# A change to a kernel

A Trainium2 kernel in raw Bass. Each change is traced through the code before it is run; then its result is given, and at the end why.

## The inputs

From the reference program:

~~~python
D_MODEL = 2048
BATCH = 1
SEQ = 256
DEPTH = 1
DEC_BATCH = 8
DEC_SEQ = 1
PAST_LEN = 2048
PAGE_SIZE = 128
A_GROUPS = 8
A_GROUP_DIM = D_MODEL // 16
A_WIDTH = A_GROUPS * A_GROUP_DIM
CHUNK = 128
B_HEADS = 8
B_HEAD_K = 128
B_HEAD_V = D_MODEL // 16
B_KW = B_HEADS * B_HEAD_K
B_VW = B_HEADS * B_HEAD_V
HGRN_CHUNK = 64
N_EXPERTS = 16
N_EXPERT_GROUPS = 4
EXPERTS_PER_GROUP = N_EXPERTS // N_EXPERT_GROUPS
TOP_K = 2
D_FF = D_MODEL // 2
ALPHA = (2.0 * DEPTH) ** 0.25
BETA = (8.0 * DEPTH) ** -0.25
LN_EPS = 1e-5
IN_COLS = 2 * A_WIDTH + 2 * B_KW + 2 * B_VW + 2 * D_MODEL
kernel_name = "hybrid_sgu_hgrn2_grouped_moe_deepnorm_step"
_drawn_inputs = setup_inputs
def setup_inputs(seed: int = 0) -> dict:
    key = jax.random.key(seed)
    ks = jax.random.split(key, 24)
    f32 = jnp.float32
    def nrm(k, shape, scale):
        return scale * jax.random.normal(k, shape, f32)
    return {
        "x_prompt": nrm(ks[0], (BATCH, SEQ, D_MODEL), 1.0),
        "x_sample": nrm(ks[1], (DEC_BATCH, DEC_SEQ, D_MODEL), 1.0),
        "state_hgrn": nrm(ks[2], (DEPTH, DEC_BATCH, B_HEADS, B_HEAD_K, B_HEAD_V), 0.5),
        "w_in": nrm(ks[3], (DEPTH, D_MODEL, IN_COLS), D_MODEL ** -0.5),
        "sgu_ln_g": 1.0 + nrm(ks[4], (DEPTH, A_WIDTH), 0.02),
        "sgu_ln_b": nrm(ks[5], (DEPTH, A_WIDTH), 0.02),
        "w_s": nrm(ks[6], (DEPTH, A_GROUPS, CHUNK, CHUNK), CHUNK ** -0.5),
        "b_s": 1.0 + nrm(ks[7], (DEPTH, A_GROUPS, CHUNK), 0.1),
        "lb_logits": nrm(ks[8], (DEPTH, B_KW), 0.5),
        "hgrn_norm_g": 1.0 + nrm(ks[9], (DEPTH, B_VW), 0.02),
        "w_out_a": nrm(ks[10], (DEPTH, A_WIDTH, D_MODEL), BETA * A_WIDTH ** -0.5),
        "w_out_b": nrm(ks[11], (DEPTH, B_VW, D_MODEL), BETA * B_VW ** -0.5),
        "w_o": nrm(ks[12], (DEPTH, D_MODEL, D_MODEL), BETA * D_MODEL ** -0.5),
        "ln1_g": 1.0 + nrm(ks[13], (DEPTH, D_MODEL), 0.02),
        "ln1_b": nrm(ks[14], (DEPTH, D_MODEL), 0.02),
        "router_w": nrm(ks[15], (D_MODEL, N_EXPERTS), D_MODEL ** -0.5),
        "router_b": nrm(ks[16], (N_EXPERTS,), 0.01),
        "w_gate": nrm(ks[17], (DEPTH, N_EXPERTS, D_MODEL, D_FF), D_MODEL ** -0.5),
        "w_up": nrm(ks[18], (DEPTH, N_EXPERTS, D_MODEL, D_FF), D_MODEL ** -0.5),
        "w_down": nrm(ks[19], (DEPTH, N_EXPERTS, D_FF, D_MODEL), BETA * D_FF ** -0.5),
        "ln2_g": 1.0 + nrm(ks[20], (DEPTH, D_MODEL), 0.02),
        "ln2_b": nrm(ks[21], (DEPTH, D_MODEL), 0.02),
    }
def setup_inputs(seed=0):
    import zlib
    import numpy as np
    out = dict(_drawn_inputs(seed))
    spreads = {}
    factors = {'sgu_ln_g': 22.142,
     'sgu_ln_b': 21.312,
     'hgrn_norm_g': 23.339,
     'ln2_g': 23.55,
     'ln2_b': 22.71,
     'router_b': 2.805,
     'b_s': 4.107}
    for name, (base, spread) in spreads.items():
        noise = np.random.default_rng([zlib.crc32(name.encode()), seed]).standard_normal(out[name].shape)
        drawn = base * np.exp(spread * noise) if base else spread * noise
        out[name] = __import__('jax').numpy.asarray(drawn.astype(out[name].dtype))
    for name, factor in factors.items():
        out[name] = (out[name] * factor).astype(out[name].dtype)
    return out
~~~

## The kernel

This version passes the check below. Parts that the changes do not touch are left out, as marked.

~~~python
from contextlib import ExitStack
import numpy as np
import concourse.bass as bass
from concourse import mybir
F32 = mybir.dt.float32
F32R = mybir.dt.float32r
I32 = mybir.dt.int32
ALU = mybir.AluOpType
ACT = mybir.ActivationFunctionType
AX = mybir.AxisListType
P = 128
D = 2048
NP_ = 256
NS = 8
T = NP_ + NS
KD = D // P
H = 8
W = H * P
FF = D // 2
E = 16
EG = 4
G4 = E // EG
CAP = 64
NOV = (2 * T) // CAP
NOVP = NOV // 2
NPAIR = E // 2
NITEM = E + NOV + 2
ALPHA = 2.0 ** 0.25
EPS = 1e-5
SLOT = 4096
FAR = 8192.0
TINY = 1e-30
GROUPS = [("f", 24, 8), ("q", 16, 8), ("i", 32, 8), ("v", 8, 8), ("g", 40, 8), ("u", 0, 8), ("ga", 48, 16), ("gb", 64, 16)]
N_IN = 80
N_OUT = 32
Q_OUT = N_OUT // 2
QUANTA = N_IN + Q_OUT + KD
QW = KD * P
UNITS = 24
# ... lines 40 to 46 stand in the diff
N_SC = 9
WARM_UP = 15
CUTS = (0, 2, 4, 6, 8, 10, 13, 16)
CHUNKS = len(CUTS) - 1
KEEP_WARM = 20
FIRST = 3
BLK = 32
NEAR = 6
def start_of(name):
    n = 0
    for g, _, k in GROUPS:
        if g == name:
            return n
        n += k
    raise KeyError(name)
TILE_COL = [first + j for _, first, tiles in GROUPS for j in range(tiles)]
def tiles_done(q):
    return q + 1 if q < N_IN else N_IN + 2 * (q - N_IN + 1) if q < N_IN + Q_OUT else q + 1 + Q_OUT
def build(nc, x_t, w_in, ws_t, w00, b_s, lng, lnb, lbl, normg, state, woa, wob, wo, ln1g, ln1b, rw, rb,
          wg, wu, wd, ln2g, ln2b, y, st_p, st_s, v_s):
    with ExitStack() as ctx:
        def sem(name):
            return ctx.enter_context(nc.semaphore(name))
        HT = H * T
        where = [16512]
        def place(name, shape):
            words = int(np.prod(shape[1:]))
            t = nc.alloc_sbuf_tensor_at(name, shape, F32, offset=where[0])
            at_byte = where[0]
            where[0] += (words * 4 + 31) // 32 * 32
            return t, at_byte
        def parts(name, shape, at_byte):
            return nc.alloc_sbuf_tensor_at(name, shape, F32R, offset=at_byte)
# ... lines 80 to 86 left out
        def ring_slot(s):
            return low[:, s, :] if s < 4 else high[:, s - 4, :]
        def by_block(slot):
            return slot.rearrange("p (k n) -> p k n", k=8)
        def slot_of(m):
            return m % 8
# ... lines 93 to 189 left out
        before = reg_qg[:, 2 * D:2 * D + P]
# ... lines 191 to 252 left out
        def halves(buf, h, side):
            return buf[:, :, 0:NP_].rearrange("p k (b w x) -> p k b w x", w=2, x=h)[:, :, :, side, :]
        def packed(h, side):
            if h < 32:
                return halves(z, h, side)
            return z[:, :, P * side:P * side + P].rearrange("p k (b x) -> p k b x", x=h)
        def total(buf, h, side):
            return halves(buf, h, side)[:, :, :, h - 1:h].broadcast_to([P, H, NP_ // (2 * h), h])
        psum = [ctx.enter_context(nc.psum_tensor(f"bank{b}", [P, 512], F32)) for b in range(8)]
        x_in = [sem(f"x_in{q}") for q in range(CHUNKS - 1)]; side_in = sem("side_in"); par_in = sem("par_in"); ws_ready = sem("ws_ready"); ln1_in = sem("ln1_in"); router_in = sem("router_in")
        landed = [sem(f"landed{s}") for s in range(8)]; both_landed = x_in[1:5]
        w_used = sem("w_used"); once_in = {7: sem("once_in7"), 9: sem("once_in9")}
        x_in.append(once_in[7])
        first_in = [sem(f"first_in{c}") for c in range(CHUNKS - 1)] + [once_in[9]]; first_hi = sem("first_hi"); first_lo = sem("first_lo")
        raw_in = [sem(f"raw_in{s}") for s in range(4)]; hi_ready = sem("hi_ready"); lo_ready = sem("lo_ready")
        xh_ready = sem("xh_ready"); xl_ready = sem("xl_ready"); yh_ready = sem("yh_ready"); yl_ready = sem("yl_ready")
        m_sum = sem("m_sum"); mh_ready = sem("mh_ready"); ml_ready = sem("ml_ready"); x_again_in = sem("x_again_in")
        consts = sem("consts"); warm = sem("warm"); pool_chain = sem("pool_chain")
        gemm = sem("gemm"); act_evac = sem("act_evac"); dve_evac = sem("dve_evac")
        lb_exp = sem("lb_exp"); lb_sub = sem("lb_sub")
        f_ready = sem("f_ready"); logf = sem("logf"); k_ready = sem("k_ready")
        i_tr = sem("i_tr"); i_ev = sem("i_ev"); v_tr = sem("v_tr"); v_ev = sem("v_ev")
        lvl_exp = sem("lvl_exp"); lvl_z = sem("lvl_z"); lvl_mm = sem("lvl_mm"); lvl_cp = sem("lvl_cp"); lvl_up = sem("lvl_up")
        kf_tr = sem("kf_tr"); kf_ev = sem("kf_ev"); st_mm = sem("st_mm"); st_ev = sem("st_ev")
        v_out = sem("v_out"); vb_in = [sem(f"vb_in{a}") for a in range(2)]; s0_in = [sem(f"s0_in{a}") for a in range(4)]
        half_stats = sem("half_stats"); s_new = sem("s_new"); s_q = sem("s_q"); s_qe = sem("s_qe"); s_o = sem("s_o"); s_oe = sem("s_oe"); s_out = [sem(f"s_out{a}") for a in range(4)]
        o_mm = sem("o_mm"); o_ev = sem("o_ev"); vs_tr = sem("vs_tr"); sgu_mm = sem("sgu_mm"); sgu_ev = sem("sgu_ev")
        v_ln = sem("v_ln"); v_ln_var = sem("v_ln_var"); v_std = sem("v_std")
        o_sq = sem("o_sq"); n_mm = sem("n_mm"); n_std = sem("n_std")
        upper_free = sem("upper_free"); outs = sem("outs"); vs_out = sem("vs_out")
        h_tr = sem("h_tr"); h_ev = sem("h_ev"); l_var = sem("l_var"); l_std = sem("l_std"); l_shift = sem("l_shift"); x1_ready = sem("x1_ready"); res_mm = sem("res_mm"); res_ev = sem("res_ev")
        rw_ready = sem("rw_ready"); sums_mm = sem("sums_mm"); sums_ready = sem("sums_ready"); raw_mm = sem("raw_mm"); raw_ev = sem("raw_ev"); lg_mm = sem("lg_mm"); r_max = sem("r_max"); r_exp = sem("r_exp")
        sel_ready = sem("sel_ready"); rank_mm = sem("rank_mm"); count_mm = sem("count_mm"); plan_ready = sem("plan_ready")
        picked = sem("picked"); g_mm = sem("g_mm"); g_ev = sem("g_ev")
# ... lines 287 to 293 stand in the diff
        LEVEL_AT = [I0 + 4, V0 + 1, V0 + 5, V0 + 10, V0 + 15, V0 + 18, V0 + 21, V0 + 24]
        KFIN_AT, STATE_AT = GA0 + 2, GA0 + 4
        SAMPLE_AT = STATE_AT + 1
        PROD_AT = SAMPLE_AT + 2
        OUT_AT = PROD_AT + 2
        assert PROD_AT + H <= GB0
        SGU_AT = OUT_AT + H - 1
        NORM_AT = SGU_AT + 4
        SUMS_AT = 8
        Y_AT = NORM_AT + 6
        block = ctx.enter_context(nc.Block())
        @block.sync
        def _(sp):
            for c in range(CHUNKS):
                col = TILE_COL[0] * P
                sp.dma_start(first_raw[:, CUTS[c]:CUTS[c + 1], :], w_in[P * CUTS[c]:P * CUTS[c + 1], col:col + FIRST * P].rearrange("(k p) n -> p k n", p=P)).then_inc(first_in[c], 16)
            def two_units(experts, m):
                a, part, q = UNIT_ORDER[m]
                rows = (FF if part == 2 else D) // 2
                return (wg, wu, wd)[part][experts[a], (q // 2) * rows:(q // 2 + 1) * rows, :].rearrange("(p k) n -> p (k n)", p=P)
            def weights(experts, m):
                at_col = SLOT * (UNIT_ORDER[m][2] % 2)
                return two_units(experts, m)[:, at_col:at_col + SLOT]
            def first_unit(m):
                sp.dma_start(ring_slot(first_slot(m)), weights((0, 1), m)).then_inc(landed[first_slot(m)], 16)
            def once_unit(m):
                sp.dma_start(once[m], weights((0, 1), m)).then_inc(once_in[m], 16)
            for q in range(FIRST, QUANTA):
                if q >= FIRST + 2:
                    sp.wait_ge(gemm, max(FIRST, tiles_done(q - 4)))
                if q < N_IN:
                    col = TILE_COL[q] * P
                    src, kk = w_in[:, col:col + P], KD
                elif q < N_IN + Q_OUT:
                    j = (q - N_IN) // 2
                    src, kk = (woa, wob)[(q - N_IN) % 2][:, 2 * P * j:2 * P * (j + 1)], H
                else:
                    j = q - N_IN - Q_OUT
                    src, kk = wo[:, P * j:P * (j + 1)], KD
                dst, src = raw_of(q).rearrange("p (k n) -> p k n", k=kk), src.rearrange("(k p) n -> p k n", p=P)
                if q == FIRST:
                    sp.dma_start(dst[:, 0:KD // 2, :], src[:, 0:KD // 2, :]).then_inc(half_raw, 16)
                    sp.dma_start(dst[:, KD // 2:KD, :], src[:, KD // 2:KD, :]).then_inc(raw_in[q % 4], 16)
                else:
                    sp.dma_start(dst, src).then_inc(raw_in[q % 4], 16)
                if q == N_IN + 8:
                    sp.dma_start(xt[:, :, :], x_t.rearrange("(k p) t -> p k t", p=P)).then_inc(x_again_in, 16)
                j = q - N_IN - Q_OUT
                if j >= 4 and j % 2 == 0 and j <= 12:
                    sp.wait_ge(gemm, N_IN + N_OUT)
                    first_unit((0, 2, 3, 4, 5)[j // 2 - 2])
            for done, m in ((KD - 2, 6), (KD - 1, 8), (KD, 1)):
                sp.wait_ge(gemm, N_IN + N_OUT + done)
                first_unit(m)
            sp.wait_ge(raw_mm, 1)
            once_unit(7)
            once_unit(9)
            def expert_pair(i, experts, first=False, last=False):
                for m in range(ONCE, SINGLES) if first else ():
                    back = 10 if m < ONCE + 7 else 9 if m < ONCE + 8 else 8
                    s = refill_slot(m)
                    sp.wait_ge(w_used, W_FREE + m - back + 1)
                    sp.dma_start(ring_slot(s), weights(experts, m)).then_inc(landed[s], 16)
                for m in range(SINGLES if first else 0, LAST_SINGLE if last else UNITS, 2):
                    s = slot_of(m)
                    if m in ALONE:
                        for one in ALONE:
                            sp.wait_ge(w_used, i * UNITS + (W_FREE + one - 7))
                            sp.dma_start(ring_slot(slot_of(one)), weights(experts, one)).then_inc(landed[slot_of(one)], 16)
                        continue
                    sp.wait_ge(w_used, i * UNITS + (W_FREE + m - 6))
                    sp.dma_start(two_slots(s), two_units(experts, m)).then_inc(both_landed[s // 2], 16)
                for m in range(LAST_SINGLE, UNITS - 4) if last else ():
                    sp.wait_ge(w_used, i * UNITS + (W_FREE + m - 7))
                    sp.dma_start(ring_slot(slot_of(m)), weights(experts, m)).then_inc(landed[slot_of(m)], 16)
                for m in range(UNITS - 4, UNITS) if last else ():
                    s, q = slot_of(m), m % 4
                    sp.wait_ge(w_used, i * UNITS + (W_FREE + m - 7))
                    src = wd[experts[1], :, 512 * q:512 * q + 512].rearrange("(k p) n -> p k n", p=P)
                    if m < UNITS - 1:
# ... lines 374 to 380 stand in the diff
            expert_pair(NPAIR - 1, (E - 2, E - 1), last=True)
            sp.wait_ge(plan_ready, 1)
            pairs = sp.value_load(plan[0:1, 0:1], min_val=0, max_val=NOVP)
            with sp.If(pairs > 0):
                sp.wait_ge(gain_ev, 4)
                sp.wait_ge(xg_ready, 5)
                with sp.Fori(0, pairs) as j:
                    e0 = sp.value_load(plan[0:1, bass.ds(j * 2 + 1, 1)], min_val=0, max_val=E - 1)
                    e1 = sp.value_load(plan[0:1, bass.ds(j * 2 + 2, 1)], min_val=0, max_val=E - 1)
                    expert_pair(j + NPAIR, (e0, e1))
            sp.wait_ge(w_used, pairs * UNITS + ((NPAIR - 1) * UNITS + W_FREE + 20))
            for a, par in enumerate((ln2g, ln2b)):
                for nn in range(4):
                    sp.dma_start(ln2q[32 * nn:32 * nn + 32, a, :], par[512 * nn:512 * nn + 512].partition_broadcast(32)).then_inc(ln2q_in, 16)
            def store(tt, c, scaled_act, scaled_dve, parts=1):
                cols = slice(512 * c, 512 * c + 512 * parts)
                if scaled_act:
                    sp.wait_ge(ya_ready, scaled_act)
                if scaled_dve:
                    sp.wait_ge(y_ready, scaled_dve)
                sp.dma_start(y[P * tt:P * tt + P, cols], acc[:, tt, cols]).then_inc(y_out, 16)
            def store_samples(nn):
                sp.dma_start(y[2 * P:2 * P + NS, 512 * nn:512 * nn + 512], acc_s[32 * nn:32 * nn + NS, :]).then_inc(y_out, 16)
            store(0, 1, 0, 1)
            store(1, 2, 2, 0, 2)
            store(1, 0, 3, 0)
            sp.wait_ge(ys_ready, 1)
            store_samples(0)
            store(0, 2, 5, 3, 2)
            store_samples(1)
            sp.wait_ge(y_out, 16 * 10)
        @block.gpsimd
        def _(pool):
# ... lines 414 to 438 left out
            with nc.allow_non_contiguous_dma(reason="small"):
                pool.dma_start(lbw[:, 0, :], lbl).then_inc(rows_in, 16)
# ... lines 441 to 508 left out
            pool.nop().then_inc(twin_ready, 1)
            pool.wait_ge(hid_ready, 2 * NPAIR - 1)
            for c in range(4):
                for a, par in enumerate((ln2g, ln2b)):
                    pool.dma_start(ln2_rows[32 * c + a:32 * c + a + 1, :], par[512 * c:512 * c + 512].unsqueeze(0)).then_inc(rows_in, 16)
# ... lines 514 to 518 left out
        def _(pe):
# ... lines 520 to 537 left out
            def transposes(done, src, batch, evacuated):
                if batch:
                    pe.wait_ge(evacuated, 3)
                for tt in range(2):
                    for j in range(4):
                        mm = pe.transpose(psum[4 + tt][:, P * j:P * (j + 1)], src[:, 4 * batch + j, P * tt:P * tt + P], ident[:, :])
                    mm.then_inc(done, 1)
                for j in range(4):
                    mm = pe.matmul(psum[6][32 * j:32 * j + NS, 0:P], src[:, 4 * batch + j, 2 * P:2 * P + NS], ident[:, :], start=True, stop=True)
# ... lines 547 to 595 left out
            def side(n):
# ... lines 597 to 605 left out
                if n in LEVEL_AT:
                    level(LEVEL_AT.index(n))
                if n in V_TR_AT:
                    v_transposes(V_TR_AT.index(n))
# ... lines 610 to 766 left out
            mm.then_inc(lg_mm, 1)
            fill(KEEP_WARM)
            pe.wait_ge(sel_ready, 1)
            pe.wait_ge(consts, 2)
            pe.matmul(psum[2][:, 0:3 * E], before[:, :], sel.rearrange("p a e -> p (a e)"), start=True, stop=False)
            for s in range(2):
                mm = pe.matmul(psum[2][:, E * (s + 1):3 * E].rearrange("p (a e) -> p a e", e=E), ones[:, :],
                               sel[:, s:s + 1, :].broadcast_to([P, 2 - s, E]), start=False, stop=(s == 1))
            mm.then_inc(rank_mm, 1)
            for s in range(3):
                mm = pe.matmul(psum[3][:, 0:E], ones[:, :], sel[:, s, :], start=(s == 0), stop=(s == 2))
            mm.then_inc(count_mm, 1)
            fill(2)
            def gather_part(p, r):
                b = psum[7 - r % 2]
                pe.wait_ge(g_ev, p * 4 + (r + 1))
                for j in range(4):
                    for tt in range(3):
                        k = 4 * r + j
                        mm = pe.matmul(b[:, P * j:P * (j + 1)], x1[:, tt, P * k:P * k + P],
                                       pick[:, tt, :, :].rearrange("p a s -> p (a s)"), start=(tt == 0), stop=(tt == 2))
                mm.then_inc(g_mm, 1)
            def gather(p, parts):
                pe.wait_ge(picked, p + 1)
                pe.wait_ge(pick_ev, p)
                for r in parts:
                    gather_part(p, r)
            def unit(i, m, first=False, own=False, last=False):
                if first and m in once:
                    pe.wait_ge(once_in[m], 32)
                    return once[m]
                if first and m < SINGLES:
                    s = first_slot(m) if m < ONCE else refill_slot(m)
# ... lines 800 to 814 stand in the diff
                else:
# ... lines 816 to 822 stand in the diff
                for kk in range(4):
                    k = 4 * q + kk
                    for half in range(2):
                        mm = pe.matmul(psum[2 * a + part][64 * half:64 * half + 64, :], xg[:, k, CAP * a:CAP * a + CAP],
                                       wt[:, kk, 512 * half:512 * half + 512], start=(k == 0), stop=(k == KD - 1))
                mm.then_inc(w_used, 1)
            def residual(i, c):
                if c == 0:
                    pe.wait_ge(ln1_in, 16 * 4)
                if c == 1:
                    pe.wait_ge(ob_act, i * 2 + 1)
                    pe.wait_ge(ob_dve, i * 2 + 1)
                if c >= 2:
                    pe.wait_ge(res_ev, c - 1)
                for a in range(2):
                    rows = slice(32 * a, 32 * a + KD)
                    for j in range(4):
                        row = 32 * a + 4 * c + j
                        mm = pe.matmul(psum[2 + 2 * (c % 2) + a][:, P * j:P * (j + 1)], ident[rows, row:row + 1].broadcast_to([KD, P]), gain_rows[rows, :],
                                       start=True, stop=True)
                mm.then_inc(res_mm, 1)
            def expert(i, a, gathered=True, last=False, first=False, own=False, with_residual=False):
                if gathered and a == 0:
                    pe.wait_ge(g_ev, i * 4 + 6)
                for part in range(2):
                    for q in range(2 if a == 1 and part == 0 else 0, 4):
                        if not gathered and part == 0:
                            if q == 0:
                                pe.wait_ge(x1_ready, 3)
                                gather_part(0, 0)
                                pe.wait_ge(x1_ready, 7)
                                gather_part(0, 1)
                            pe.wait_ge(g_ev, 3 + q)
                        gate_or_up(i, a, part, q, first, own, last)
                        if last and a:
# ... lines 858 to 863 left out
                        if last and a == 0 and part == 0:
                            scatter(i - 1, ((0, 1, 2), (3, 4), (5, 6), (7, 8))[q])
            def pick_transposed(i, first=False, last=False):
                pe.wait_ge(weighted, i + 1)
                if not first:
                    pe.wait_ge(sc_ev, i * N_SC)
                for tt in range(3):
                    m = P if tt < 2 else 32
                    mm = pe.transpose(psum[7][:, P * tt:P * tt + m], pick[0:m, tt, :, :].rearrange("p a s -> p (a s)"), ident[0:m, 0:m])
                if last:
                    for tt in range(3):
                        m = P if tt < 2 else 32
                        for half in range(2):
                            mm = pe.matmul(psum[6][64 * half:64 * half + 64, P * tt:P * tt + m], pick[0:m, tt, 1 - half, :], ident[0:m, 0:m], start=True, stop=True)
                mm.then_inc(pick_tr, 1)
            def scatter_first(i, done):
                if done == 1:
                    pe.wait_ge(ob_act, i * 2 + 2)
                    pe.wait_ge(ob_dve, i * 2 + 2)
                    pe.wait_ge(pick_ev, i + 1)
                    for nn in range(4):
                        half, cols = nn % 2, slice(512 * (nn // 2), 512 * (nn // 2) + 512)
                        rows = slice(64 * half, 64 * half + 64)
                        mm = pe.matmul(psum[6 + half][32 * nn:32 * nn + 32, :], (pick_t, pick_swap)[half][rows, 2 * P:2 * P + 32], ob[rows, cols], start=True, stop=True)
                        if nn >= 2:
                            mm.then_inc(early_mm, 1)
                elif 2 <= done < 6:
                    tt, two = divmod(done - 2, 2)
                    pe.wait_ge(early_ev, 2 * (done - 2) + 1)
                    for half in range(2):
                        rows = slice(64 * half, 64 * half + 64)
                        pe.matmul(psum[6 + half][:, :], (pick_t, pick_swap)[half][rows, P * tt:P * tt + P], ob[rows, 512 * two:512 * two + 512], start=True, stop=True).then_inc(early_mm, 1)
            def hid_transposed(i, a):
                pe.wait_ge(hid_ready, i * 2 + (a + 1))
# ... lines 898 to 909 stand in the diff
                            mm = pe.matmul(psum[4 + nn // 2][64 * (nn % 2):64 * (nn % 2) + 64, :], hidt[:, k % 4, k // 4, :],
                                           wt[:, kk, 512 * nn:512 * nn + 512], start=(k == 0), stop=(k == 7))
                    mm.then_inc(w_used, 1)
            def gain_out():
                for c in range(4):
                    rows = slice(32 * c, 32 * c + 2)
                    mm = pe.matmul(psum[c if c < 2 else 4 + c][:, :], ident[rows, 32 * c:32 * c + 1].broadcast_to([2, P]), ln2_rows[rows, :], start=True, stop=True)
                return mm
            def down_last(i):
                pe.wait_ge(rows_in, 16 * 9)
                pe.wait_ge(pick_ev, i + 1)
                pe.wait_ge(early_ev, 9)
                gain_out().then_inc(gain_mm, 1)
                pe.wait_ge(ob_act, i * 2 + 2)
                pe.wait_ge(ob_dve, i * 2 + 2)
                fill(1, psum[5])
                hid_transposed(i, 1)
                fill(2, psum[5])
                pe.wait_ge(hid_ev, i * 2 + 2)
                pe.wait_ge(ob_act, i * 2 + 2)
                pe.wait_ge(ob_dve, i * 2 + 2)
                for c in range(4):
                    if c >= 2:
                        pe.wait_ge(lob_act, c - 1)
                    wt = column_unit(20 + c)
# ... lines 935 to 940 stand in the diff
                        if c and k == 3:
                            scatter_last(i, c - 1)
                    mm.then_inc(w_used, 1)
                scatter_last(i, 3)
                for nn in range(4):
                    for half, chosen in enumerate((pick_swap, pick_t)):
                        rows = slice(64 * half, 64 * half + 64)
                        mm = pe.matmul(psum[4 + half][32 * nn:32 * nn + 32, 0:256], chosen[rows, 2 * P:2 * P + 32], ob[rows, 256 * nn:256 * nn + 256], start=True, stop=True)
                mm.then_inc(sc_mm, 1)
            def scatter_last(i, c):
                if c < 3:
                    pe.wait_ge(lob_act, c + 1)
                else:
                    pe.wait_ge(ob_act, i * 2 + 3)
                if c == 0:
                    pe.wait_ge(gain_ev, 4)
                if c:
                    pe.wait_ge(sc_ev, i * N_SC + 2 * c)
                for tt in range(2):
                    for half, chosen in enumerate((pick_swap, pick_t)):
                        rows = slice(64 * half, 64 * half + 64)
                        mm = pe.matmul(psum[6 + half][:, 256 * tt:256 * tt + 256], chosen[rows, P * tt:P * tt + P], ob[rows, 256 * c:256 * c + 256], start=True, stop=True)
                        if tt:
                            mm.then_inc(sc_mm, 1)
            def scatter(i, blocks=range(N_SC)):
                for b in blocks:
                    if b == 0:
                        pe.wait_ge(ob_act, i * 2 + 3)
                        pe.wait_ge(ob_dve, i * 2 + 3)
                        pe.wait_ge(pick_ev, i + 1)
                        pe.wait_ge(g_ev, i * 4 + 10)
                        for nn in range(4):
                            mm = pe.matmul(psum[6][32 * nn:32 * nn + 32, :], pick_t[:, 2 * P:2 * P + 32], ob[:, 512 * nn:512 * nn + 512], start=True, stop=True)
                        mm.then_inc(sc_mm, 1)
                        continue
                    tt, nn = divmod(b - 1, 4)
                    if b > 1:
                        pe.wait_ge(sc_ev, i * N_SC + (b - 1))
                    pe.matmul(psum[6 + b % 2][:, :], pick_t[:, P * tt:P * tt + P], ob[:, 512 * nn:512 * nn + 512], start=True, stop=True).then_inc(sc_mm, 1)
            def pair(i, first=False, last=False, own=False, with_residual=False):
                expert(i, 0, not first, last, first, own, with_residual)
                if not first and not last and not own:
                    scatter(i - 1)
# ... lines 984 to 993 stand in the diff
                else:
                    gather(i + 1, range(3))
                    hid_transposed(i, 1)
                    gather(i + 1, range(3, 4))
                    down(i, 1, first=first, own=own)
                    if own:
                        scatter(i)
            pe.wait_ge(picked, 1)
            pair(0, first=True)
            with pe.Fori(1, NPAIR - 2) as i:
                pair(i)
            pair(NPAIR - 2, with_residual=True)
            def sample_stats():
                pe.wait_ge(twin_ready, 1)
                pe.wait_ge(s_part, 1)
                pe.matmul(psum[0][:, 2 * P:2 * P + 24], twins, by_quad.rearrange("p n s -> p (n s)"), start=True, stop=True).then_inc(s_avg, 1)
            def norm_bank(tt, c):
                return psum[(0, 1, 2, 4)[c] if tt == 0 else (3, 6, 7, 5)[c]]
            def carried(tt, c, ready):
                pe.wait_ge(xg_ready, ready)
                pe.matmul(norm_bank(tt, c)[:, :], ident[:, :], scaled_acc[:, tt, 512 * c:512 * c + 512], start=True, stop=False)
            def shifted(tt, c):
                rows = slice(32 * c, 32 * c + 2)
                pe.matmul(norm_bank(tt, c)[:, :], shift_rows[rows, P * tt:P * tt + P], ln2_rows[rows, :], start=(tt == 0 and c < 3), stop=True).then_inc(rank_two, 1)
            def last_norm(made):
                carried(1, 0, made + 2)
                pe.wait_ge(sc_ev, (NPAIR - 1) * N_SC + 8)
                carried(1, 1, made + 4)
                carried(1, 2, made + 5)
                fill(5)
                pe.wait_ge(shift_ready, 1)
                for tt in range(2):
                    for c in range(4):
                        coef = nm[:, 0:2] if tt == 0 and c < 3 else mv[:, tt, 0:3:2]
                        mm = pe.matmul(psum[0][32 * c:32 * c + 2, P * tt:P * tt + P], coef, ident[:, :], start=True, stop=True)
                mm.then_inc(shift_mm, 1)
                pe.wait_ge(sc_ev, NPAIR * N_SC)
                carried(1, 3, made + 6)
                pe.wait_ge(shift_ev, 1)
# ... lines 1033 to 1037 left out
                carried(0, 3, made + 7)
# ... lines 1039 to 1045 left out
            pair(NPAIR - 1, last=True)
            with pe.If(pairs < 1):
                last_norm(0)
            with pe.Else():
                gather(NPAIR, range(4))
                with pe.Fori(0, pairs) as j:
                    pair(j + NPAIR, own=True)
                pe.wait_ge(sc_ev, pairs * N_SC + NPAIR * N_SC)
                gain_out().then_inc(gain_mm, 1)
                last_norm(5)
        @block.scalar
        def _(act):
# ... lines 1058 to 1070 left out
            for c in range(CHUNKS):
# ... lines 1072 to 1075 left out
                act.dma_start(raw_x[:, part, :], x_t[P * CUTS[c]:P * CUTS[c + 1], :].rearrange("(k p) t -> p k t", p=P)).then_inc(x_in[c], 16)
            for c in range(CHUNKS):
                part = slice(CUTS[c], CUTS[c + 1])
                act.wait_ge(x_in[c], 16)
# ... lines 1080 to 1085 left out
            act.wait_ge(half_raw, 16)
# ... lines 1087 to 1103 left out
            for n in range(N_IN):
                name, j = evac_of[n]
                act.wait_ge(gemm, n + 1)
                src = psum[n % 4][:, 0:T]
                if name == "f":
                    act.activation(pcum[:, j, :], src, ACT.Sigmoid)
                    act.activation(kf[:, j, :], src, ACT.Sigmoid, scale=-1.0).then_inc(act_evac, 1)
                else:
# ... lines 1112 to 1123 left out
                    act.activation(dest[name][:, j, :], src, func[name]).then_inc(act_evac, 1)
# ... lines 1125 to 1139 left out
                if n in LEVEL_AT[:-1]:
                    exps(LEVEL_AT.index(n) + 1)
# ... lines 1142 to 1157 left out
                if n == Y_AT:
                    act.wait_ge(upper_free, 1)
                    for br, src in ((0, u), (1, qf)):
                        act.copy(y_parts[:, br, 0, :, :], src).then_inc(yh_ready, 1)
# ... lines 1162 to 1187 left out
            def pair(i, last=False):
                for a in range(2):
                    act.wait_ge(w_used, i * UNITS + (W_FREE + (8, 20)[a]))
                    if last and a:
# ... lines 1192 to 1196 left out
                    if a == 0:
                        act.wait_ge(pick_tr, i + 1)
                        if last:
                            act.copy(pick_swap, psum[6][:, 0:2 * P + 32])
                        act.copy(pick_t, psum[7][:, 0:2 * P + 32]).then_inc(pick_ev, 1)
                    if last and a:
                        act.wait_ge(gain_mm, 1)
                        for c in range(4):
                            act.copy(ln2_gain[:, 512 * c:512 * c + 512], psum[c if c < 2 else 4 + c][:, :]).then_inc(gain_ev, 1)
                        act.activation(spare[:, 2:3], eps, ACT.Sqrt)
                        for c in range(4):
                            act.wait_ge(w_used, i * UNITS + (W_FREE + 20 + c + 1))
                            act.copy(ob[:, 256 * c:256 * c + 256], psum[4 + c % 2][:, 0:256]).then_inc(lob_act if c < 3 else ob_act, 1)
                    else:
                        act.wait_ge(w_used, i * UNITS + (W_FREE + (14, 24)[a]))
                        if last:
# ... lines 1213 to 1218 left out
            pair(NPAIR - 1, last=True)
            act.wait_ge(plan_ready, 1)
            pairs = act.value_load(plan[0:1, 0:1], min_val=0, max_val=NOVP)
            with act.If(pairs > 0):
                with act.Fori(0, pairs) as j:
                    pair(j + NPAIR)
                act.wait_ge(gain_mm, 2)
                for c in range(4):
                    act.copy(ln2_gain[:, 512 * c:512 * c + 512], psum[c if c < 2 else 4 + c][:, :]).then_inc(gain_ev, 1)
                act.wait_ge(again, 3)
            act.wait_ge(l_var, 3)
            act.activation(mv[:, 0:2, 2], mv[:, 0:2, 1], ACT.Sqrt, bias=eps).then_inc(l_std, 1)
            act.wait_ge(shift_mm, 1)
            act.copy(shift_rows[0:98, :], psum[0][0:98, 0:2 * P]).then_inc(shift_ev, 1)
            def scaled(tt, c, made):
                act.wait_ge(rank_two, made)
                bank = psum[(3, 6, 7, 5)[c] if tt else 4]
                act.activation(acc[:, tt, 512 * c:512 * c + 512], bank[:, :], ACT.Identity, scale=mv[:, tt, 3:4]).then_inc(ya_ready, 1)
# ... lines 1237 to 1243 left out
            act.wait_ge(ya_ready, 4)
            act.dma_start(y[P:2 * P, 512:1024], acc[:, 1, 512:1024]).then_inc(y_out, 16)
            act.wait_ge(y_ready, 2)
            act.dma_start(y[0:P, 0:512], acc[:, 0, 0:512]).then_inc(y_out, 16)
            act.wait_ge(ys_ready, 1)
            for nn in range(2, 4):
                act.dma_start(y[2 * P:2 * P + NS, 512 * nn:512 * nn + 512], acc_s[32 * nn:32 * nn + NS, :]).then_inc(y_out, 16)
        @block.vector
        def _(dve):
# ... lines 1253 to 1266 left out
            for c in range(CHUNKS):
# ... lines 1268 to 1273 left out
                if c == CHUNKS - 2:
                    dve.wait_ge(rows_in, 16)
# ... lines 1276 to 1312 left out
            def copies(lv):
# ... lines 1314 to 1319 left out
                if lv >= 5:
                    x = 1 << lv
                    for n in range(P // x):
                        tt, first = divmod(2 * x * n, P)
                        ins = dve.tensor_copy(sc[first:first + x, :, tt, first + x:first + 2 * x],
# ... lines 1325 to 1456 left out
            for br, src in ((0, u), (1, qf)):
                lo_to(Y_AT + 2 + br)
                dve.wait_ge(yh_ready, br + 1)
                dve.tensor_tensor(y_parts[:, br, 1, :, :], src, y_parts[:, br, 0, :, :].bitcast(F32), ALU.subtract).then_inc(yl_ready, 1)
# ... lines 1461 to 1564 left out
            first = grank.unsqueeze(2).broadcast_to([P, 12, EG])
            dve.scalar_tensor_tensor(out=by_group(sel), in0=first, scalar=0.5, in1=by_group(mask2), op0=ALU.is_lt, op1=ALU.mult).then_inc(sel_ready, 1)
            link(dve.scalar_tensor_tensor(out=by_group(chosen), in0=first, scalar=0.5, in1=by_group(top2), op0=ALU.is_lt, op1=ALU.mult))
# ... lines 1568 to 1620 left out
            def result_first(i):
                dve.wait_ge(w_used, i * UNITS + (W_FREE + 14))
                dve.tensor_copy(ob[:, 512:1024], psum[5][:, :]).then_inc(ob_dve, 1)
            def add_first(i):
                dve.wait_ge(early_mm, 2)
# ... lines 1626 to 1628 left out
                ins.then_inc(early_ev, 1)
                for tt in range(2):
                    for nn in range(4):
                        part = acc[:, tt, 512 * nn:512 * nn + 512]
                        dve.wait_ge(early_mm, 2 + 4 * tt + nn + 1)
                        dve.tensor_tensor(part, part, psum[6 + nn % 2][:, :], ALU.add).then_inc(early_ev, 1)
# ... lines 1635 to 1643 left out
            def gain_part(tt, c):
                cols = slice(512 * c, 512 * c + 512)
                dve.tensor_tensor(scaled_acc[:, tt, cols], acc[:, tt, cols], ln2_gain[:, cols], ALU.mult).then_inc(xg_ready, 1)
            def hidden(i, a, last=False):
                dve.wait_ge(silu, i * 2 + (a + 1))
                if last:
# ... lines 1650 to 1652 left out
            def result(i, a):
                dve.wait_ge(w_used, i * UNITS + (W_FREE + (14, 24)[a]))
# ... lines 1655 to 1667 left out
            def residual(c):
                gain, bias = psum[2 + 2 * (c % 2)], psum[3 + 2 * (c % 2)]
                quad = slice(32 * c, 32 * c + 32)
                first = slice(0, 32)
# ... lines 1672 to 1676 left out
                dve.scalar_tensor_tensor(out=part1[quad, 2, :], in0=natural(2, first, c), scalar=ALPHA, in1=gain[first, :], op0=ALU.mult, op1=ALU.mult)
# ... lines 1678 to 1683 left out
            def pair(i, last=False, own=False, with_residual=False):
# ... lines 1685 to 1688 left out
                if last:
                    add_scattered(i - 1)
                hidden(i, 0)
                if not last and not own:
                    add_scattered(i - 1)
                if not last:
                    choose_next(i)
                if last:
# ... lines 1697 to 1700 left out
                hidden(i, 1, last)
                if last:
                    dve.wait_ge(early_ev, N_SC)
                    dve.memset(nm[:, 1:2], 1.0)
                    for c in range(4):
# ... lines 1706 to 1708 left out
                        if c == 0:
                            dve.wait_ge(gain_ev, 4)
# ... lines 1711 to 1720 left out
                else:
                    take_gathered(i + 1)
                    result(i, 1)
                    if own:
# ... lines 1725 to 1746 left out
            pair(NPAIR - 1, last=True)
# ... lines 1748 to 1753 left out
            def scaled(c, made):
                cols = slice(512 * c, 512 * c + 512)
                dve.wait_ge(rank_two, made)
                dve.scalar_tensor_tensor(out=acc[:, 0, cols], in0=scaled_acc[:, 0, cols], scalar=mv[:, 0, 3:4], in1=psum[c][:, :],
                                         op0=ALU.mult, op1=ALU.add).then_inc(y_ready, 1)
            def last_norm(own):
                if own:
# ... lines 1761 to 1764 left out
                dve.tensor_tensor(nm[:, 0:1], mv[:, 0, 0:1], mv[:, 0, 3:4], ALU.mult).then_inc(shift_ready, 1)
                if own:
                    sample_add(1)
                gain_part(1, 3)
                if own:
# ... lines 1770 to 1773 left out
                dve.tensor_tensor(by_quad, stat[:, 2, 0:1, :].broadcast_to([P, 4, 6]), quad_mask.unsqueeze(2).broadcast_to([P, 4, 6]), ALU.mult).then_inc(s_part, 1)
                gain_part(0, 3)
                dve.wait_ge(s_avg, 1)
                dve.bn_aggr(ms[:, 0:2], psum[0][:, 2 * P:2 * P + 24]).then_inc(l_var, 1)
                gain_part(0, 2)
                dve.wait_ge(xg_ready, 8 if own else 13)
# ... lines 1780 to 1782 left out
                dve.wait_ge(ln2q_in, 16 * 8)
                link(dve.scalar_tensor_tensor(out=acc_s, in0=acc_s, scalar=ms[:, 0:1], in1=ln2q[:, 0, :], op0=ALU.subtract, op1=ALU.mult))
                dve.scalar_tensor_tensor(out=acc_s, in0=acc_s, scalar=ms[:, 3:4], in1=ln2q[:, 1, :], op0=ALU.mult, op1=ALU.add).then_inc(ys_ready, 1)
# ... lines 1786 to 1790 left out
            with dve.Else():
# ... lines 1792 to 1797 left out
                with dve.Fori(0, pairs) as j:
                    pair(j + NPAIR, own=True)
# ... lines 1800 to 1803 left out
                ins.then_inc(again, 1)
                dve.wait_ge(again, 1)
                for tt in range(2):
                    dve.bn_aggr(mv[:, tt, 0:2], stat[:, tt, 0:4, :].rearrange("p n s -> p (n s)")).then_inc(again, 1)
                dve.wait_ge(again, 3)
                dve.tensor_scalar(mv[:, 0:2, 0], mv[:, 0:2, 0], -1.0, None, ALU.mult)
                dve.wait_ge(gain_ev, 8)
# ... lines 1811 to 1845 left out
~~~

## The check

Each version is built for the chip and then run in the instruction-level simulator with its race detector on. The run must end, and the outputs must be finite and agree with the reference within bounds. A version can fail by a data race, a semaphore race, a deadlock, NaN or inf, wrong values, a read of memory that it has not written, or a refusal by the build. The simulator fills memory that was never written with NaN and refuses most reads of bytes that still belong to an earlier tile. The race detector takes semaphore waits and drains, with what follows from them, as order. Queue order serves between TensorE's matmuls and transposes, except in the row-tile case below; on another engine it does not order a compute instruction's write after an earlier compute instruction's read, whatever the distance. It also counts as data races, when nothing orders them, two engines on one PSUM bank and 32-partition quadrant, reads included; two matmuls from different row tiles of one tiling mode into one bank and quadrant; and two Pool instructions in which different Q7 cores both read or both write the same 16 partitions, the cores being counted from each operand's start partition. A wait on an engine's compute instruction covers its earlier compute instructions. Most reads of SBUF or PSUM bytes last written under another tensor's name are refused, padding included.

## Change 1, to the kernel above

~~~diff
--- before.py
+++ after.py
@@ -40,7 +40,7 @@
 W_FREE = 0
 ONCE = 10
 SINGLES = ONCE + 10
-LAST_SINGLE = 14
+LAST_SINGLE = 8
 ALONE = (18, 19)
 UNIT_ORDER = [(0, p, q) for p in (0, 1) for q in range(4)] + [(1, 0, 0), (1, 0, 1)] + [(0, 2, q) for q in range(4)] + [(1, p, q) for p in range(3) for q in range(4) if (p, q) not in ((0, 0), (0, 1))]
 LEVELS = 8
@@ -287,7 +287,7 @@
         silu = sem("silu"); hid_ready = sem("hid_ready"); hid_tr = sem("hid_tr"); hid_ev = sem("hid_ev")
         ob_act = sem("ob_act"); ob_dve = sem("ob_dve"); weighted = sem("weighted"); pick_tr = sem("pick_tr"); pick_ev = sem("pick_ev")
         sc_mm = sem("sc_mm"); sc_ev = sem("sc_ev")
-        early_mm = sem("early_mm"); early_ev = sem("early_ev"); half_in = x_in[0]; half_raw = sem("half_raw"); rows_in = sem("rows_in"); gain_mm = sem("gain_mm"); gain_ev = sem("gain_ev"); xg_ready = sem("xg_ready"); shift_ready = sem("shift_ready"); shift_mm = sem("shift_mm"); shift_ev = sem("shift_ev"); rank_two = sem("rank_two"); ya_ready = sem("ya_ready"); ln2q_in = sem("ln2q_in"); twin_ready = sem("twin_ready"); s_part = sem("s_part"); s_avg = sem("s_avg"); lob_act = sem("lob_act"); again = sem("again"); y_ready = sem("y_ready"); ys_ready = sem("ys_ready"); y_out = sem("y_out")
+        early_mm = sem("early_mm"); early_ev = sem("early_ev"); half_in = x_in[0]; quarter_in = x_in[5]; half_raw = sem("half_raw"); rows_in = sem("rows_in"); gain_mm = sem("gain_mm"); gain_ev = sem("gain_ev"); xg_ready = sem("xg_ready"); shift_ready = sem("shift_ready"); shift_mm = sem("shift_mm"); shift_ev = sem("shift_ev"); rank_two = sem("rank_two"); ya_ready = sem("ya_ready"); ln2q_in = sem("ln2q_in"); twin_ready = sem("twin_ready"); s_part = sem("s_part"); s_avg = sem("s_avg"); lob_act = sem("lob_act"); again = sem("again"); y_ready = sem("y_ready"); ys_ready = sem("ys_ready"); y_out = sem("y_out")
         zeroed = sem("zeroed"); dve_chain = sem("dve_chain")
         I0, V0, U0, GA0, GB0 = (start_of(s) for s in ("i", "v", "u", "ga", "gb"))
         DIAG_AT, I_TR_AT, V_TR_AT = I0 + 1, (I0 + 5, V0), (V0 + 4, V0 + 8)
@@ -374,7 +374,8 @@
                         sp.dma_start(by_block(ring_slot(s)), src).then_inc(landed[s], 16)
                     else:
                         sp.dma_start(by_block(ring_slot(s))[:, 0:4, :], src[:, 0:4, :]).then_inc(landed[s], 16)
-                        sp.dma_start(by_block(ring_slot(s))[:, 4:8, :], src[:, 4:8, :]).then_inc(half_in, 16)
+                        sp.dma_start(by_block(ring_slot(s))[:, 4:6, :], src[:, 4:6, :]).then_inc(half_in, 16)
+                        sp.dma_start(by_block(ring_slot(s))[:, 6:8, :], src[:, 6:8, :]).then_inc(quarter_in, 16)
             expert_pair(0, (0, 1), first=True)
             with sp.Fori(1, NPAIR - 1) as i:
                 expert_pair(i, (i * 2, i * 2 + 1))
@@ -800,15 +801,16 @@
                     pe.wait_ge(landed[s], 16 if m < ONCE else 32 if m < ONCE + 8 else 48)
                     return ring_slot(s)
                 s = slot_of(m)
+                if last and m >= LAST_SINGLE:
+                    alone = i * 16 if s in (2, 3) else 0
+                    pe.wait_ge(landed[s], alone + (48 if m < LAST_SINGLE + 8 else 64))
+                    return ring_slot(s)
                 if m in ALONE and not first:
-                    pe.wait_ge(landed[s], i * 16 + 48)
-                    return ring_slot(s)
-                if last and m >= LAST_SINGLE:
-                    pe.wait_ge(landed[s], 48)
+                    pe.wait_ge(landed[s], i * 16 + (64 if own else 48))
                     return ring_slot(s)
                 made = (1 if s >= 4 else 0) + m // 8 + 1
                 if own:
-                    made -= (1, 0, 1, 2)[s // 2]
+                    made -= (2, 1, 2, 2)[s // 2]
                 doubles = 2 if s // 2 == 1 else 3
                 if first:
                     pe.wait_ge(both_landed[s // 2], 16 * 2)
@@ -816,7 +818,7 @@
                     pe.wait_ge(both_landed[s // 2], i * (16 * doubles) + 16 * (made + 1 - doubles))
                 return ring_slot(s)
             def column_unit(m):
-                pe.wait_ge(landed[slot_of(m)], 64 if m >= UNITS - 2 else 48)
+                pe.wait_ge(landed[slot_of(m)], 64)
                 return by_block(ring_slot(slot_of(m)))
             def gate_or_up(i, a, part, q, first, own=False, last=False):
                 wt = unit(i, UNIT_ORDER.index((a, part, q)), first, own, last).rearrange("p (k n) -> p k n", k=4)
@@ -898,12 +900,12 @@
                 for j in range(4):
                     mm = pe.transpose(psum[2 * a][:, P * j:P * (j + 1)], hid[:, P * j:P * (j + 1)], ident[:, :])
                 mm.then_inc(hid_tr, 1)
-            def down(i, a, first=False, own=False):
+            def down(i, a, first=False, own=False, last=False):
                 pe.wait_ge(hid_ev, i * 2 + (a + 1))
                 pe.wait_ge(ob_act, i * 2 + (a + 1))
                 pe.wait_ge(ob_dve, i * 2 + (a + 1))
                 for q in range(4):
-                    wt = unit(i, UNIT_ORDER.index((a, 2, q)), first, own).rearrange("p (k n) -> p k n", k=2)
+                    wt = unit(i, UNIT_ORDER.index((a, 2, q)), first, own, last).rearrange("p (k n) -> p k n", k=2)
                     for kk in range(2):
                         k = 2 * q + kk
                         for nn in range(4):
@@ -935,6 +937,8 @@
                     for k in range(8):
                         if c == 3 and k == 4:
                             pe.wait_ge(half_in, 32)
+                        if c == 3 and k == 6:
+                            pe.wait_ge(quarter_in, 32)
                         for half in range(2):
                             mm = pe.matmul(psum[4 + c % 2][64 * half:64 * half + 64, 0:256], hidt[:, k % 4, k // 4, :],
                                            wt[:, k, 256 * half:256 * half + 256], start=(k == 0), stop=(k == 7))
@@ -984,10 +988,10 @@
                 if with_residual:
                     pe.wait_ge(res_ev, 4)
                 for q in range(2):
-                    gate_or_up(i, 1, 0, q, first, own)
+                    gate_or_up(i, 1, 0, q, first, own, last)
                 hid_transposed(i, 0)
                 pick_transposed(i, first, last)
-                down(i, 0, first, own)
+                down(i, 0, first, own, last)
                 expert(i, 1, last=last, first=first, own=own)
                 if last:
                     down_last(i)
~~~

### Trace

1. The diff, hunk by hunk.
   - Hunk 1: `LAST_SINGLE` goes from 14 to 8.
   - Hunk 2: the new name `quarter_in = x_in[5]`.
   - Hunk 3: the tail of unit 23 splits into blocks 4:6 (`half_in`) and 6:8 (`quarter_in`).
   - Hunk 4: `unit` moves its `last` branch ahead of `ALONE`, adds `alone = i * 16` for slots 2 and 3, uses 64 for own pairs, and changes the `made` offsets to (2, 1, 2, 2).
   - Hunk 5: `column_unit` always waits for 64.
   - Hunk 6: `down` takes `last` and passes it to `unit`.
   - Hunk 7: a PE wait on `quarter_in` at c == 3, k == 6.
   - Hunk 8: `last` is passed to the two `gate_or_up` calls and to `down(i, 0, ...)`.

2. Baseline of `landed` before the last pair. `first_unit` runs for m = 0, 2, 3, 4, 5, 6, 8, 1, eight units. The waits of 16, 32 and 48 in `unit` for first-pair units fit one refill per slot for m = 10..17, with 18 and 19 as a third load. `refill_slot` is left out. The middle wait `i * 16 + 48` on slots 2 and 3 at i = 1 is 64, which fits 48 there after the first pair. So slots 0, 1 and 4..7 stand at 32, and slots 2 and 3 at 48. Six middle pairs (i = 1..6) add 16 each to slots 2 and 3 through `ALONE`, giving 144.

3. Baseline of `both_landed`. It is `x_in[1:5]`, each holding 16 from the x load. In the first pair m = 20 and 22 add 16 to entries 2 and 3: 16, 16, 32, 32. A middle pair adds 48, 32, 48, 48 (m = 18 goes alone). After i = 6: 304, 208, 320, 320.

4. Last pair, i = 7, double loads. `range(0, 8, 2)` gives m = 0, 2, 4, 6, one per entry: 320, 224, 336, 336. PE waits by the formula: s = 0 gives 336 + 16*(1+1-3) = 320; s = 2 gives 224 + 0 = 224; s = 4 and 6 have made = 2, giving 336. All four are equal to the count reached.

5. Last pair, single loads m = 8..19. Could a slot count and its wait disagree?
   - Slots 0 and 1: m = 8, 9 bring 48, and m = 16, 17 bring 64. Waits: 48 for m < 16, else 64.
   - Slots 2 and 3: m = 10, 11 bring 160, and m = 18, 19 bring 176. Waits: 112 + 48 = 160 and 112 + 64 = 176.
   - Slots 4..7: m = 12..15 bring 48. Waits: 48.
   - m = 20..23 bring slots 4..7 to 64, and `column_unit` waits for 64. On slots 4 and 5 the old 48 would now be met by m = 12, 13, so the raised value is needed and is there.

   The `last` test comes before `ALONE`, so 18 and 19 do not stop at 7*16 + 48 = 160, which m = 10, 11 would already meet.

6. Does every last-pair consumer with m >= 8 pass `last`? Units 8 and 9 go through `gate_or_up(i, 1, 0, q, first, own, last)`. Units 10..13 go through `down(i, 0, first, own, last)`; the order matches `def down(i, a, first=False, own=False, last=False)`. Units 14..19 go through `expert(i, 1, last=last, ...)` and `gate_or_up(i, a, part, q, first, own, last)`. Units 20..23 use `column_unit`. The other `down(i, 1, first=first, own=own)` runs only outside the last pair. None is missed.

7. Overwrite order. A single load of m waits for `w_used >= i*24 + m - 7`, so unit m-8, the slot's previous holder, has finished. For m = 8 that is 169, unit 0 of the pair; the load writes slot 0 alone while slot 1 still holds unit 1. For m = 12 it is 173, unit 4. The increment sits on the matmul, and the Trainium skill's TensorE page says matmuls complete in program order, so the count covers the reads. Unit 0's wait also covers the double DMA that wrote the slot.

8. Can two DMAs in flight share one semaphore, the hazard the skill's DMA page describes? On `landed[0]`, m = 16 is issued at w_used 177, after unit 8's matmuls, which themselves followed the wait for 48. Slots 4..7 go the same way: m = 20 needs unit 12 used. The three parts of unit 23 increment three different semaphores. No mixing.

9. Data of single loads. `weights` takes `two_units` for the even or odd q at column 0 or 4096. UNIT_ORDER[8..19] starts each double on an even q of one expert and part, so each half is the bytes the double load would have put there. The down units 10..13 are also loaded singly in the first pair by this same function.

10. `quarter_in`. `x_in` has entries 0..5 from the comprehension before `once_in[7]` is appended, so `x_in[5]` exists and lies outside `both_landed`. It gets 16 at chunk 5 (`act.wait_ge(x_in[c], 16)`) and 16 more from unit 23: 32, the value waited for. `half_in` is likewise 16 + 16 = 32. The first increment is long consumed, since the GEMM depends on x. Other waiters on it may stand in lines left out, but a wait for 16 on the x load belongs to the start of the kernel.

11. Coverage of slot 7. Blocks 0:4 go under landed[7] = 64, blocks 4:6 under `half_in` at k = 4, and blocks 6:8 under `quarter_in` at k = 6. The c == 3 guard is on both waits, and `k` rises in order. The DMA shapes are [128, 2, 512] on both sides.

12. Own pairs, i = 8 first. Entries stand at 320, 224, 336, 336.
    - m = 0: made = 1-2 = -1, so 384 - 48 = 336 = 320 + 16.
    - m = 2: made = 0, so 256 - 16 = 240 = 224 + 16.
    - m = 4: made = 0, so 384 - 32 = 352 = 336 + 16. m = 6 gives the same.
    - m = 20: made = 2, so 384 = 336 + 48.
    - `ALONE`: 176 + 16 = 192 = 128 + 64.

    Each further pair adds 48, 32, 48, 48 and 16, which are the coefficients of i.

13. Own-pair overwrites: m = 0 at i = 8 waits for 186 = 168 + 18, so units 16 and 17 of the last pair are done with slots 0 and 1. After the rings, `ln2q` waits for unit 19 used, a condition whose count did not change.

14. Deadlock: SP issues m = 8..23 in order, each held only by unit m-8, which PE reaches without needing m. The largest wait, 64 on slot 7, is met by m = 23's first part. No cycle.

15. Weighing. No fault was found. The riskiest new access is the read of slots 2 and 3 in the last pair at m = 10, 11, 18 and 19; `alone = i * 16 if s in (2, 3) else 0` with 48 or 64 closes it. The remaining doubt is in hidden users of `x_in[5]` and in `refill_slot`. The forecast is a pass.

Verdict before the run: it passes the check (chance of passing: 93 in 100).

### Result

The version passed the check. It also gave the right result on a Trainium2 chip.

## Why change 1 passed

A near version failed with a data race:

~~~text
RaceCondition: Single-core race (core 0)
READ(ring_low_49) without proper synchronization with prior op WRITE(ring_low_49) that updates landed2 to 160, but this READ only waited on landed2 >= 144. The prior op is SDMA packets on HWDGE queue of SP (qSPDynamicHW) engines 0,1,2,3,4,5,6,7,8,9,10,11,12,13,14,15 (#224 on engine 0).
Prior Instruction I-443 :  SP DMACopy wait:S[w_used]>=171 out=[dt.float32@ring_low_49_set+8192:[[16384, 128], [1, 4096]]] in=[dt.float32@wd_set+29360128:[[8192, 128], [1, 4096]]] queue=qSPDynamicHW mode=Copy oob_is_err=True cce_op=AluOpType.bypass single_packet=False ant_dge_precooked=True  update:S[landed2]+=16
[cut]
~~~

From that version to this one:

~~~diff
--- before.py
+++ after.py
@@ -803,5 +803,5 @@
                 s = slot_of(m)
                 if last and m >= LAST_SINGLE:
-                    alone = (i - 1) * 16 if s in (2, 3) else 0
+                    alone = i * 16 if s in (2, 3) else 0
                     pe.wait_ge(landed[s], alone + (48 if m < LAST_SINGLE + 8 else 64))
                     return ring_slot(s)
~~~

In the last pair, units 8 to 19 now load singly. Slots 2 and 3 were the easiest place to break, because their `landed` counts already hold the `ALONE` loads of the six middle pairs: 48 + 6 * 16 = 144. The load of unit 10 or 11 brings 160, and that of unit 18 or 19 brings 176. With i = 7, `alone = i * 16 if s in (2, 3) else 0` adds 112, so the waits are 112 + 48 = 160 and 112 + 64 = 176.

The near version used `(i - 1) * 16`, that is 96 + 48 = 144. That value was already reached before unit 10's DMA. The message says exactly this: I-443 waits for `w_used` >= 171 = 168 + 10 - 7, writes at column 8192 (slot 2) and "updates landed2 to 160, but this READ only waited on landed2 >= 144".

The rule comes from the message and the Trainium skill's DMA page: data has landed only when the wait covers that DMA's full increment. The other slots carry no such per-pair term: 48 and 64 fit their 32 plus one or two loads. The base counts for the first pair rest partly on `refill_slot`, which is left out, but 144 and 160 agree with the message.

The trace in hindsight. The forecast was right. Step 5 decided it: it set 160 and 176 against the slot counts for units 10, 11, 18 and 19, and step 15 named `alone` as the riskiest line. One step is false. Step 14 says "The largest wait, 64 on slot 7"; the largest `landed` wait in the last pair is 176 on slots 2 and 3, which units 18 and 19 meet, so the absence of a cycle stands. Step 2 inferred `refill_slot` from the waits, and the message's 160 confirms its count for slot 2. Step 10 left open hidden users of `x_in[5]`; the pass shows no fault there in the run checked.

To carry over. When loads move from a shared double semaphore to per-slot ones late in a loop, add up each slot's count from all earlier pairs, and check that every wait equals the count after its own DMA, not before it.
